# Gate-matrix pipeline of the expert phase unrolled per token tile on the Scalar and Vector engines, with deferred stage stores and two waits moved on the Tensor engine

A Trainium2 kernel in raw Bass, reviewed for correctness before it was run.

## The reference

~~~python
import jax
import jax.numpy as jnp
from jax import lax
import numpy as np
D_MODEL = 1024
BATCH = 1
SEQ = 512
DEPTH = 1
HEAD_DIM = 64
A_HEADS = 4
IDX_HEADS = 8
IDX_DIM = 32
DSA_TOPK_MAX = 256
B_HEADS = 4
B_KV_HEADS = 2
WINDOW = 128
C_HEADS = 4
MOBA_BLOCK = 256
MOBA_TOPK = 3
MOBA_Q_CHUNK = 64
D_HEADS = 4
Q_BLOCK = 128
N_BRANCH = 4
BRANCH_WIDTH = 4 * HEAD_DIM
PEER_HEADS = 8
N_KEYS = 128
N_EXPERTS = N_KEYS * N_KEYS
PEER_QDIM = 128
PEER_TOPK = 16
PEER_CHUNK = 128
LN_EPS = 1e-5
NEG_INF = -1e30
DEEPNORM_ALPHA = (2 * DEPTH) ** 0.25
DEEPNORM_BETA = (8 * DEPTH) ** -0.25
IN_WIDTHS = (
    A_HEADS * HEAD_DIM, HEAD_DIM, HEAD_DIM,
    IDX_HEADS * IDX_DIM, IDX_DIM, IDX_HEADS,
    B_HEADS * HEAD_DIM, B_KV_HEADS * HEAD_DIM, B_KV_HEADS * HEAD_DIM,
    C_HEADS * HEAD_DIM, C_HEADS * HEAD_DIM, C_HEADS * HEAD_DIM,
    D_HEADS * HEAD_DIM, D_HEADS * HEAD_DIM, D_HEADS * HEAD_DIM,
    N_BRANCH * D_MODEL,
)
IN_COLS = sum(IN_WIDTHS)
V_COLUMN_GROUPS = (2, 8, 11, 14)
kernel_name = 'hybrid_dsa_swa_moba_stickbreak_peer'
def layer_norm(x, g, b):
    xf = x.astype(jnp.float32)
    mu = jnp.mean(xf, axis=-1, keepdims=True)
    var = jnp.mean(jnp.square(xf - mu), axis=-1, keepdims=True)
    return ((xf - mu) * lax.rsqrt(var + LN_EPS)).astype(g.dtype) * g + b
def alibi_slopes():
    n = A_HEADS + B_HEADS + C_HEADS
    s = 2.0 ** (-8.0 * jnp.arange(1, n + 1, dtype=jnp.float32) / n)
    return s[0::3], s[1::3], s[2::3]
def dsa_attention(q, k, v, q_idx, k_idx, w_idx, slopes):
    bn, s_len = q.shape[:2]
    n_sel = min(DSA_TOPK_MAX, s_len // 4)
    pos_k = jnp.arange(s_len)
    idx_scale = (IDX_DIM * IDX_HEADS) ** -0.5
    k_idx32 = k_idx.astype(jnp.float32)
    k32 = k.astype(jnp.float32)
    v32 = v.astype(jnp.float32)
    gather = jax.vmap(lambda t, ix: t[ix])
    def block(i):
        t0 = i * Q_BLOCK
        pos_q = t0 + jnp.arange(Q_BLOCK)
        qi = lax.dynamic_slice_in_dim(q_idx, t0, Q_BLOCK, 1).astype(jnp.float32)
        wi = lax.dynamic_slice_in_dim(w_idx, t0, Q_BLOCK, 1).astype(jnp.float32)
        qa = lax.dynamic_slice_in_dim(q, t0, Q_BLOCK, 1).astype(jnp.float32)
        rel = jax.nn.relu(jnp.einsum('bqhd,bsd->bqhs', qi, k_idx32))
        score = jnp.einsum('bqhs,bqh->bqs', rel, wi) * idx_scale
        score = jnp.where(pos_k[None, :] <= pos_q[:, None], score, -jnp.inf)
        _, sel = lax.top_k(score, n_sel)
        valid = sel <= pos_q[None, :, None]
        kg = gather(k32, sel)
        vg = gather(v32, sel)
        logits = jnp.einsum('bqhd,bqnd->bhqn', qa, kg) * (HEAD_DIM ** -0.5)
        dist = (pos_q[None, :, None] - sel).astype(jnp.float32)
        logits = logits - slopes[None, :, None, None] * dist[:, None]
        logits = jnp.where(valid[:, None], logits, NEG_INF)
        p = jax.nn.softmax(logits, axis=-1)
        return jnp.einsum('bhqn,bqnd->bqhd', p, vg)
    out = lax.map(block, jnp.arange(s_len // Q_BLOCK))
    return jnp.moveaxis(out, 0, 1).reshape(bn, s_len, A_HEADS * HEAD_DIM)
def swa_sink_attention(q, k, v, sinks, slopes):
    bn, s_len = q.shape[:2]
    w = WINDOW
    nb = s_len // w
    grp = B_HEADS // B_KV_HEADS
    qb = q.astype(jnp.float32).reshape(bn, nb, w, B_KV_HEADS, grp, HEAD_DIM)
    kb = k.astype(jnp.float32).reshape(bn, nb, w, B_KV_HEADS, HEAD_DIM)
    vb = v.astype(jnp.float32).reshape(bn, nb, w, B_KV_HEADS, HEAD_DIM)
    shift = lambda t: jnp.pad(t, ((0, 0), (1, 0), (0, 0), (0, 0), (0, 0)))[:, :-1]
    kk = jnp.concatenate([shift(kb), kb], axis=2)
    vv = jnp.concatenate([shift(vb), vb], axis=2)
    logits = jnp.einsum('bnqkgd,bnskd->bnkgqs', qb, kk) * (HEAD_DIM ** -0.5)
    i = jnp.arange(w)[:, None]
    j = jnp.arange(2 * w)[None, :]
    dist = w + i - j
    band = (dist >= 0) & (dist < WINDOW)
    has_prev = jnp.arange(nb)[:, None, None] > 0
    valid = band[None] & (has_prev | (j >= w)[None])
    sl = slopes.reshape(B_KV_HEADS, grp)[:, :, None, None]
    logits = logits - sl * dist.astype(jnp.float32)
    logits = jnp.where(valid[None, :, None, None], logits, NEG_INF)
    sink = jnp.broadcast_to(sinks.astype(jnp.float32).reshape(B_KV_HEADS, grp, 1, 1), logits.shape[:-1] + (1,))
    p = jax.nn.softmax(jnp.concatenate([logits, sink], axis=-1), axis=-1)[..., :-1]
    o = jnp.einsum('bnkgqs,bnskd->bnqkgd', p, vv)
    return o.reshape(bn, s_len, B_HEADS * HEAD_DIM)
def moba_attention(q, k, v, slopes):
    bn, s_len, nh, hd = q.shape
    nblk = -(-s_len // MOBA_BLOCK)
    s_pad = nblk * MOBA_BLOCK
    n_top = min(MOBA_TOPK, nblk - 1)
    pad = ((0, 0), (0, s_pad - s_len), (0, 0), (0, 0))
    kp = jnp.pad(k.astype(jnp.float32), pad)
    vp = jnp.pad(v.astype(jnp.float32), pad)
    k_blk = kp.reshape(bn, nblk, MOBA_BLOCK, nh, hd).transpose(0, 3, 1, 2, 4)
    v_blk = vp.reshape(bn, nblk, MOBA_BLOCK, nh, hd).transpose(0, 3, 1, 2, 4)
    k_mean = jnp.mean(k_blk, axis=3)
    scale = hd ** -0.5
    offs = jnp.arange(MOBA_BLOCK)
    gather = jax.vmap(jax.vmap(lambda tb, ix: tb[ix]))
    def chunk(i):
        t0 = i * MOBA_Q_CHUNK
        pos_q = t0 + jnp.arange(MOBA_Q_CHUNK)
        own = t0 // MOBA_BLOCK
        qc = lax.dynamic_slice_in_dim(q, t0, MOBA_Q_CHUNK, 1).astype(jnp.float32)
        k_own = lax.dynamic_slice_in_dim(kp, own * MOBA_BLOCK, MOBA_BLOCK, 1)
        v_own = lax.dynamic_slice_in_dim(vp, own * MOBA_BLOCK, MOBA_BLOCK, 1)
        pos_own = own * MOBA_BLOCK + offs
        lo = jnp.einsum('bqhd,bshd->bhqs', qc, k_own) * scale
        lo = lo - slopes[:, None, None] * (pos_q[:, None] - pos_own[None, :]).astype(jnp.float32)
        lo = jnp.where(pos_own[None, :] <= pos_q[:, None], lo, NEG_INF)
        if n_top == 0:
            p_own = jax.nn.softmax(lo, axis=-1)
            return jnp.einsum('bhqs,bshd->bqhd', p_own, v_own)
        gate = jnp.einsum('bqhd,bhnd->bhqn', qc, k_mean)
        gate = jnp.where(jnp.arange(nblk) < own, gate, -jnp.inf)
        _, sel = lax.top_k(gate, n_top)
        ks = gather(k_blk, sel)
        vs = gather(v_blk, sel)
        pos_sel = sel[..., None] * MOBA_BLOCK + offs
        ls = jnp.einsum('bqhd,bhqnsd->bhqns', qc, ks) * scale
        ls = ls - slopes[None, :, None, None, None] * (pos_q[None, None, :, None, None] - pos_sel).astype(jnp.float32)
        ls = jnp.where((sel < own)[..., None], ls, NEG_INF)
        ls = ls.reshape(bn, nh, MOBA_Q_CHUNK, n_top * MOBA_BLOCK)
        p = jax.nn.softmax(jnp.concatenate([ls, lo], axis=-1), axis=-1)
        p_sel = p[..., :n_top * MOBA_BLOCK].reshape(bn, nh, MOBA_Q_CHUNK, n_top, MOBA_BLOCK)
        p_own = p[..., n_top * MOBA_BLOCK:]
        return (jnp.einsum('bhqns,bhqnsd->bqhd', p_sel, vs)
                + jnp.einsum('bhqs,bshd->bqhd', p_own, v_own))
    out = lax.map(chunk, jnp.arange(s_len // MOBA_Q_CHUNK))
    return jnp.moveaxis(out, 0, 1).reshape(bn, s_len, nh * hd)
def stick_breaking_attention(q, k, v):
    bn, s_len, nh, hd = q.shape
    k32 = k.astype(jnp.float32)
    v32 = v.astype(jnp.float32)
    pos_k = jnp.arange(s_len)
    scale = hd ** -0.5
    def block(i):
        t0 = i * Q_BLOCK
        pos_q = t0 + jnp.arange(Q_BLOCK)
        qb = lax.dynamic_slice_in_dim(q, t0, Q_BLOCK, 1).astype(jnp.float32)
        z = jnp.einsum('bqhd,bshd->bhqs', qb, k32) * scale
        strict = pos_k[None, :] < pos_q[:, None]
        log_keep = jnp.where(strict, jax.nn.log_sigmoid(-z), 0.0)
        log_after = lax.cumsum(log_keep, axis=3, reverse=True) - log_keep
        a = jnp.where(strict, jnp.exp(jax.nn.log_sigmoid(z) + log_after), 0.0)
        return jnp.einsum('bhqs,bshd->bqhd', a, v32)
    out = lax.map(block, jnp.arange(s_len // Q_BLOCK))
    return jnp.moveaxis(out, 0, 1).reshape(bn, s_len, nh * hd)
def token_mixer_sublayer(x, w_in, w_branch, w_out, sinks, slopes_a, slopes_b, slopes_c):
    bn, s_len, _ = x.shape
    proj = x @ w_in
    offsets = [int(o) for o in np.cumsum(IN_WIDTHS)[:-1]]
    (qa, ka, va, qi, ki, wi, qb, kb, vb, qc, kc, vc, qd, kd, vd, g) = jnp.split(proj, offsets, axis=-1)
    hd = lambda t, h: t.reshape(bn, s_len, h, HEAD_DIM)
    y_a = dsa_attention(hd(qa, A_HEADS), ka, va, qi.reshape(bn, s_len, IDX_HEADS, IDX_DIM), ki, wi, slopes_a)
    y_b = swa_sink_attention(hd(qb, B_HEADS), hd(kb, B_KV_HEADS), hd(vb, B_KV_HEADS), sinks, slopes_b)
    y_c = moba_attention(hd(qc, C_HEADS), hd(kc, C_HEADS), hd(vc, C_HEADS), slopes_c)
    y_d = stick_breaking_attention(hd(qd, D_HEADS), hd(kd, D_HEADS), hd(vd, D_HEADS))
    ys = jnp.stack([y_a, y_b, y_c, y_d], axis=2)
    branches = jnp.einsum('bsnc,ncd->bsnd', ys, w_branch)
    gates = jax.nn.sigmoid(g.reshape(bn, s_len, N_BRANCH, D_MODEL).astype(jnp.float32))
    merged = jnp.sum(gates * branches, axis=2)
    return merged @ w_out
def peer_ffn(x, wq, subkeys, u, v):
    bn, s_len, d = x.shape
    t_len = bn * s_len
    xt = x.reshape(t_len, d)
    q = (xt @ wq).astype(jnp.float32).reshape(t_len, PEER_HEADS, 2, PEER_QDIM // 2)
    sub = jnp.einsum('thpd,hpkd->thpk', q, subkeys.astype(jnp.float32))
    s_top, i_top = lax.top_k(sub, PEER_TOPK)
    cand = s_top[:, :, 0, :, None] + s_top[:, :, 1, None, :]
    sc, ci = lax.top_k(cand.reshape(t_len, PEER_HEADS, PEER_TOPK * PEER_TOPK), PEER_TOPK)
    i1 = jnp.take_along_axis(i_top[:, :, 0], ci // PEER_TOPK, axis=-1)
    i2 = jnp.take_along_axis(i_top[:, :, 1], ci % PEER_TOPK, axis=-1)
    eid = (i1 * N_KEYS + i2).reshape(t_len, PEER_HEADS * PEER_TOPK)
    gate = jax.nn.softmax(sc, axis=-1).reshape(t_len, PEER_HEADS * PEER_TOPK)
    n_chunks = t_len // PEER_CHUNK
    def chunk(args):
        xc, ec, gc = args
        ug = u[ec]
        h = jax.nn.gelu(jnp.einsum('cd,ced->ce', xc, ug).astype(jnp.float32), approximate=False)
        return jnp.einsum('ce,ced->cd', gc * h, v[ec])
    out = lax.map(chunk, (xt.reshape(n_chunks, PEER_CHUNK, d),
                          eid.reshape(n_chunks, PEER_CHUNK, -1),
                          gate.reshape(n_chunks, PEER_CHUNK, -1)))
    return out.reshape(bn, s_len, d)
def setup_inputs(seed: int = 0) -> dict:
    key = jax.random.key(seed)
    ks = jax.random.split(key, 13)
    nrm = lambda k, shape: jax.random.normal(k, shape, jnp.float32)
    x = nrm(ks[0], (BATCH, SEQ, D_MODEL))
    bounds = np.concatenate([[0], np.cumsum(IN_WIDTHS)])
    col_scale = np.ones((IN_COLS,), np.float32)
    for gi in V_COLUMN_GROUPS:
        col_scale[bounds[gi]:bounds[gi + 1]] = DEEPNORM_BETA
    w_in = nrm(ks[1], (DEPTH, D_MODEL, IN_COLS)) * (D_MODEL ** -0.5) * jnp.asarray(col_scale)
    w_branch = nrm(ks[2], (DEPTH, N_BRANCH, BRANCH_WIDTH, D_MODEL)) * (BRANCH_WIDTH ** -0.5 * DEEPNORM_BETA)
    w_out = nrm(ks[3], (DEPTH, D_MODEL, D_MODEL)) * (D_MODEL ** -0.5 * DEEPNORM_BETA)
    attn_sinks = 0.5 * nrm(ks[4], (DEPTH, B_HEADS))
    ln1_g = 1.0 + 0.02 * nrm(ks[5], (DEPTH, D_MODEL))
    ln1_b = 0.02 * nrm(ks[6], (DEPTH, D_MODEL))
    peer_wq = nrm(ks[7], (DEPTH, D_MODEL, PEER_HEADS * PEER_QDIM)) * (D_MODEL ** -0.5)
    peer_subkeys = nrm(ks[8], (DEPTH, PEER_HEADS, 2, N_KEYS, PEER_QDIM // 2)) * ((PEER_QDIM // 2) ** -0.5)
    peer_u = nrm(ks[9], (DEPTH, N_EXPERTS, D_MODEL)) * (D_MODEL ** -0.5 * DEEPNORM_BETA)
    peer_v = nrm(ks[10], (DEPTH, N_EXPERTS, D_MODEL)) * ((PEER_HEADS * PEER_TOPK) ** -0.5 * DEEPNORM_BETA)
    ln2_g = 1.0 + 0.02 * nrm(ks[11], (DEPTH, D_MODEL))
    ln2_b = 0.02 * nrm(ks[12], (DEPTH, D_MODEL))
    return {'x': x, 'w_in': w_in, 'w_branch': w_branch, 'w_out': w_out, 'attn_sinks': attn_sinks,
            'ln1_g': ln1_g, 'ln1_b': ln1_b, 'peer_wq': peer_wq, 'peer_subkeys': peer_subkeys,
            'peer_u': peer_u, 'peer_v': peer_v, 'ln2_g': ln2_g, 'ln2_b': ln2_b}
def reference(x, w_in, w_branch, w_out, attn_sinks, ln1_g, ln1_b, peer_wq, peer_subkeys,
              peer_u, peer_v, ln2_g, ln2_b):
    slopes_a, slopes_b, slopes_c = alibi_slopes()
    h = x
    for l in range(DEPTH):
        mix = token_mixer_sublayer(h, w_in[l], w_branch[l], w_out[l], attn_sinks[l],
                                   slopes_a, slopes_b, slopes_c)
        h = layer_norm(DEEPNORM_ALPHA * h + mix, ln1_g[l], ln1_b[l])
        ffn = peer_ffn(h, peer_wq[l], peer_subkeys[l], peer_u[l], peer_v[l])
        h = layer_norm(DEEPNORM_ALPHA * h + ffn, ln2_g[l], ln2_b[l])
    return h
_drawn_inputs = setup_inputs
def setup_inputs(seed=0):
    import zlib
    import numpy as np
    out = dict(_drawn_inputs(seed))
    spreads = {}
    factors = {'attn_sinks': 8.0,
     'ln1_g': 2.697,
     'ln1_b': 2.731,
     'peer_wq': 4.89,
     'peer_subkeys': 4.872,
     'peer_u': 5.183,
     'peer_v': 4.875,
     'ln2_g': 2.827,
     'ln2_b': 2.887}
    for name, (base, spread) in spreads.items():
        noise = np.random.default_rng([zlib.crc32(name.encode()), seed]).standard_normal(out[name].shape)
        drawn = base * np.exp(spread * noise) if base else spread * noise
        out[name] = jnp.asarray(drawn.astype(out[name].dtype))
    for name, factor in factors.items():
        out[name] = (out[name] * factor).astype(out[name].dtype)
    return out
~~~

## The kernel before

This version passed the check below.

Parts that the change does not touch are left out, as marked.

~~~python
import concourse.bass as bass
from concourse import mybir
F32 = mybir.dt.float32
F32R = mybir.dt.float32r
U32 = mybir.dt.uint32
ALU = mybir.AluOpType
ACT = mybir.ActivationFunctionType
P = 128
S = 512
NT = S // P
DM = 1024
KC = DM // P
HD = 64
SCALE = HD ** -0.5
NH = 4
IH, ID = 8, 32
IDX_SCALE = (IH * ID) ** -0.5
TOPK = 128
EH, EK = 8, 16
NK = 128
ALPHA = 2.0 ** 0.25
EPS = 1e-5
BIG = 1.0e30
UNSEEN = -2.0e38
TAKEN = -3.0e38
SLOPES = [2.0 ** (-8.0 * i / 12) for i in range(1, 13)]
N_IDX = 3
N_FIRST = N_IDX + 6
N_FILL = 29
N_ATT = N_FIRST + N_FILL
N_GATE_KEPT = 16
N_MERGE = 24
U_OUT = N_ATT + N_MERGE
U_WQ = U_OUT + KC
U_EXP = U_WQ + KC
U_VAL = U_EXP + P
U_END = U_VAL + P
RAW = 4
HI_AHEAD = 3
LO_AHEAD = 2
TOK = 32
NB = S // TOK
ROUTE_UNITS = 12
BANK_EXP = N_ATT + 16
HEADS = [("C", h) for h in range(NH)] + [("D", h) for h in range(NH)] + \
        [("B", h) for h in range(NH)] + [("A", h) for h in range(NH)]
Y_SLOT = {"A": 0, "B": 2, "C": 4, "D": 6}
SET = {"C": 0, "B": 0, "D": 6, "A": 6}
SLOPE = {"A": SLOPES[0::3], "B": SLOPES[1::3], "C": SLOPES[2::3]}
V_CHUNK = {"A": 0, "C": 1, "D": 3, "B": 5}
UNITS = [("proj", s) for s in (6, 7, 9)] + [("proj", s) for s in range(6)] + \
# ... lines 52 to 55 left out
V_UNITS = {2: (9, 0), 7: (4, 1), 8: (5, 2), 13: (10, 3), 14: (11, 4), 20: (4, 5)}
QK_DONE = {"C": 7, "D": 13, "B": 20, "A": 27}
MERGE = []
# ... lines 59 to 86 left out
def peer_block(nc, xT, x_rows, w_units, u_units, v_rows, sinks, ln1_g, ln1_b, subk, ln2_g, ln2_b,
# ... lines 88 to 97 left out
    R = 80
# ... lines 99 to 166 left out
    ps = nc.alloc_psum_tensor("ps", [P, 8, S], F32)
    def sem(name):
        return nc.alloc_semaphore(name)
# ... lines 170 to 202 left out
    def score_bank(s):
        return ps[:, 2 + s % 2, :]
    def gate_part(quad, part):
        s = 2 + 2 * (quad % 2)
        return ps[:, s:s + 2, :].rearrange("p c (t a j) -> p (c t) a j", t=2, a=2)[:, :, part, :]
# ... lines 208 to 211 left out
    with nc.Block() as block:
        @block.sync
        def _(sp):
# ... lines 215 to 252 left out
            def load_values(m):
                for k in range(RAW):
                    load_unit(U_VAL + k, v_rows[:, bass.ds(4 * m + k, 1), :].rearrange("p a d -> p (a d)"), 4 * m)
            sp.wait_ge(gate_read, 2 + P)
            for s in range(2):
                sp.wait_ge(stage_out[s], 16 * (NB // 2 + 1))
            load_gates(0, 0, None)
            load_values(0)
# ... lines 261 to 274 left out
        def _(pool):
# ... lines 276 to 329 left out
            with pool.Fori(0, NT) as b:
                plain(8, U_EXP + ROUTE_UNITS, 28 * b)
                with pool.Fori(0, 2) as i:
                    for body in range(2):
                        for k in range(4):
                            split_lo(U_EXP + ROUTE_UNITS + 8 + 4 * body + k + LO_AHEAD, 28 * b + 8 * i)
                            for quad in (2 * k, 2 * k + 1):
                                q = 32 * b + 16 * i + 8 * body + quad
                                pool.wait_ge(match_set, q + 1)
                                pool.tensor_tensor(
                                    right[:, quad % 2, :, 0, :], match[:, quad % 2],
                                    g_hi[:, bass.ds(64 * i + 32 * body + 4 * quad, 4)].bitcast(F32)
                                    .unsqueeze(2).to_broadcast([P, 4, P]), ALU.mult).then_inc(right_set, 1)
                plain(4, U_EXP + ROUTE_UNITS + 24, 28 * b)
            plain(4, U_EXP + 124, 0)
            with pool.Fori(0, (P - 4) // 4) as i:
                plain(4, U_VAL, 4 * i)
            for k in range(4 - LO_AHEAD):
# ... lines 348 to 351 left out
        def _(act):
            def split_hi(n, in_loop=0):
                act.wait_ge(raw_in[n % RAW], 4 * in_loop + 16 * (n // RAW + 1))
                if n >= RAW:
                    act.wait_ge(unit_done, in_loop + n - RAW + 1)
                act.activation(w_hi[:, n % RAW, :], raw[:, n % RAW, :], ACT.Copy).then_inc(hi_done, 1)
            def projected(n):
                kind, k = UNITS[n]
                act.wait_ge(unit_done, n + 1)
                act.activation(projT[:, k, :] if kind == "proj" else gates[:, k, :], ps[:, n % 2, :], ACT.Copy)\
                    .then_inc(bank_read, 1)
            def v_to_tokens(n):
                i = plan["v", n][0]
                act.wait_ge(tp_full, i + 1)
                act.activation(v_tok[:, V_UNITS[n][1]], ps[:, 4 + i % 2, :].rearrange("p (t c) -> p t c", t=NT),
                               ACT.Copy).then_inc(tp_read_act, 1)
            def relu_scores(first):
                for s in range(first, first + 4):
# ... lines 370 to 372 left out
                    n = (s // IH + 2) * P
                    act.activation(tmp[:, s % 2, :n], score_bank(s)[:, :n], ACT.Relu, scale=IDX_SCALE)\
                        .then_inc(relu_done, 1)
            def exponents(u, half):
                kind, h = HEADS[u]
                if kind != "D":
                    su = softmax_index(u)
                    act.wait_ge(nbias_set, 2 * su + half + 1)
                    for t in (2 * half, 2 * half + 1):
                        n, o = keys_of(kind, t)[1], row_at(kind, t)
                        act.activation(row[u % 2][:, o:o + n], row[u % 2][:, o:o + n], ACT.Exp, scale=SCALE,
                                       bias=nbias[:, u % 2, t:t + 1], accum_out=rsum[:, u % 2, t:t + 1])\
                            .then_inc(exp_done, 1)
# ... lines 386 to 402 left out
            def weights(u, half):
                kind, _ = HEADS[u]
                for i in (2 * half, 2 * half + 1):
                    idx, _by, _n = plan["u", u, i]
                    if kind != "D":
                        n = (S - i * P) if kind != "B" else min(2, NT - i) * P
                        act.wait_ge(tp_full, idx + 1)
                        act.activation(colw[:, col_at(i):col_at(i) + n], ps[:, 4 + idx % 2, i * P:i * P + n],
                                       ACT.Copy).then_inc(tp_read_act, 1)
                    else:
                        kt = keys_scored(u, i)
# ... lines 414 to 422 left out
            for c in range(0, KC, 2):
                act.wait_ge(x_in[c // 2], 16)
                act.activation(tok_hi[:, c:c + 2, :], x_raw[:, c:c + 2, :], ACT.Copy).then_inc(x_hi, 1)
            for n in range(1, HI_AHEAD):
                split_hi(n)
            act.wait_ge(const_in, 16)
            for n in range(N_FIRST):
                unit(n)
                if n == N_IDX - 1:
                    act.wait_ge(bank_read, N_IDX)
                    for r in range(0, P, ID):
                        act.dma_start(projT[r:r + ID, 8, :], projT[HD:HD + ID, 9, :]).then_inc(kidx_in, 16)
                if n == N_IDX:
                    v_to_tokens(2)
                if n >= N_IDX:
                    relu_scores(4 * (n - N_IDX))
            v_to_tokens(7)
            v_to_tokens(8)
            for u in range(-1, 16):
                for half in range(2):
# ... lines 443 to 445 left out
                    if u >= 0:
                        weights(u, half)
                        if n - 1 in V_UNITS and n - 1 >= N_FIRST:
                            v_to_tokens(n - 1)
                        if n < N_ATT:
                            unit(n)
            act.wait_ge(pv_done, 16)
            for p in range(8):
                act.wait_ge(y_set, p + 1)
                s = Y_SLOT[HEADS[2 * p][0]] + p % 2
                act.activation(y_hi[:, s, :], y[:, s, :], ACT.Copy).then_inc(y_hi_set, 1)
            late = 0
            for k, (kind, c) in enumerate(MERGE):
# ... lines 459 to 462 left out
                if kind == "gate":
                    act.wait_ge(unit_done, n + 1)
                    act.wait_ge(merge_step, 4 * (c // 4 - NH) + 1)
                    act.activation(gates[:, c - 16, :], ps[:, late % 2, :], ACT.Sigmoid).then_inc(bank_read, 1)
                    late += 1
                elif c + 1 < NH:
# ... lines 469 to 472 left out
            act.wait_ge(sk_in, 32)
            act.activation(sk_hi[:], sk_raw[:], ACT.Copy).then_inc(sk_hi_set, 1)
            def root(t, var_sem, std_sem):
                act.wait_ge(var_sem, t + 1)
                act.activation(stdev[:, t:t + 1], var_eps[:, t:t + 1], ACT.Sqrt).then_inc(std_sem, 1)
            def hT_high(t):
                act.wait_ge(hT_full, t + 1)
                act.activation(tok_hi[:, :, t * P:(t + 1) * P],
                               ps[:, 2 * t:2 * t + 2, :].rearrange("p a (c q) -> p (a c) q", c=4), ACT.Copy)\
                    .then_inc(hT_hi, 1)
            root(0, var_set, std_set)
# ... lines 484 to 490 left out
            root(3, var_set, std_set)
            hT_high(2)
            hT_high(3)
            for h in range(EH):
                n = U_WQ + h
                if h >= 1:
                    split_hi(n + HI_AHEAD)
                act.wait_ge(unit_done, n + 1)
                act.activation(q_hi[:, h, :], ps[:, h, :], ACT.Copy).then_inc(q_hi_set, 1)
            for f in range(16):
                act.wait_ge(sub_full, f + 1)
                act.activation(sub[:, f // 4, S * (f % 4):S * (f % 4) + S], ps[:, 2 + f % 4, :], ACT.Copy)\
                    .then_inc(sub_set, 1)
            def expert_unit(j, in_loop, first=False, before=lambda: None):
                n = U_EXP + j
                split_hi(n + HI_AHEAD, in_loop)
                before()
                act.wait_ge(unit_done, in_loop + n + 1)
                if not first or j >= 2:
                    act.wait_ge(gelu_out[j % 2], 8 * in_loop + 16 * (j // 2))
                act.activation(gelu_t[:, j % 2, :], ps[:, j % 2, :], ACT.Gelu).then_inc(bank_read, 1)
                act.wait_ge(bank_read, in_loop + BANK_EXP + j + 1)
                act.dma_start(gelu_d[bass.ds(in_loop + j, 1)].rearrange("a p t -> p (a t)"), gelu_t[:, j % 2, :])\
                    .then_inc(gelu_out[j % 2], 16)
            def right_low(b, i, body, k):
                for quad in (2 * k, 2 * k + 1):
                    act.wait_ge(match_set, 32 * b + 16 * i + 8 * body + quad + 1)
                    for t in range(4):
                        last = act.activation(right[:, quad % 2, t, 1, :], match[:, quad % 2, t, :], ACT.Copy,
                                              scale=g_lo[:, bass.ds(64 * i + 32 * body + 4 * quad + t, 1)].bitcast(F32))
                    last.then_inc(right_lo_set, 1)
            for s in range(2):
                act.sem_inc(stage_out[s], 16)
            for k in range(4):
                expert_unit(k, 0, first=True)
            with act.Fori(0, ROUTE_UNITS // 4 - 1) as i:
                for k in range(4):
                    expert_unit(4 + k, 4 * i)
            with act.Fori(0, NT) as b:
                for k in range(4):
                    expert_unit(ROUTE_UNITS + k, 28 * b)
                act.wait_ge(gexp_in, b + 1)
                act.activation(pick[:, 2, :], pick[:, 2, :], ACT.Exp).then_inc(gexp_done, 1)
                for k in range(4, 8):
                    expert_unit(ROUTE_UNITS + k, 28 * b)
                with act.Fori(0, 2) as i:
                    for body in range(2):
                        for k in range(4):
                            expert_unit(ROUTE_UNITS + 8 + 4 * body + k, 28 * b + 8 * i,
                                        before=lambda: right_low(b, i, body, k))
                            if k == 0:
                                act.wait_ge(stage_out[body], 32 * b + 16 * i + 16)
                            for quad in (2 * k, 2 * k + 1):
                                act.wait_ge(gate_full, 32 * b + 16 * i + 8 * body + quad + 3)
                                act.activation(
                                    stage[body][:, :, 4 * quad:4 * quad + 4].rearrange("p j t -> p t j"),
                                    gate_part(quad, 0), ACT.Copy).then_inc(high_out, 1)
                        act.wait_ge(gate_read, 32 * b + 16 * i + 8 * body + 8 + 2)
                        act.dma_start(gate_d[bass.ds(4 * b + 2 * i + body, 1)].rearrange("a p j t -> p (a j t)"),
                                      stage[body][:].rearrange("p j t -> p (j t)")).then_inc(stage_out[body], 16)
                for k in range(4):
                    expert_unit(ROUTE_UNITS + 24 + k, 28 * b)
            for k in range(4):
                expert_unit(124 + k, 0)
            def gh_high(j, in_loop):
                act.wait_ge(gh_set, in_loop + j + 1)
                act.wait_ge(unit_done, in_loop + U_VAL + j - 3)
                act.activation(gh_hi[:, j % 4, :], gh[:, j % 2, :], ACT.Copy).then_inc(gh_hi_set, 1)
            gh_high(0, 0)
            gh_high(1, 0)
            with act.Fori(0, (P - 4) // 4) as i:
                for k in range(4):
                    split_hi(U_VAL + k + HI_AHEAD, 4 * i)
                    gh_high(k + 2, 4 * i)
            split_hi(U_END - 1)
            for j in (P - 2, P - 1):
                gh_high(j, 0)
            for t in range(NT):
                root(t, var2_set, std2_set)
        @block.vector
        def _(dve):
            step = [0]
            def link(ins):
                step[0] += 1
                ins.then_inc(dve_step, 1)
# ... lines 576 to 608 left out
            def scores(u, half):
                kind, h = HEADS[u]
                s0 = 24 + 4 * u + 2 * half
                if kind != "D":
# ... lines 613 to 618 left out
                    for i in range(2):
# ... lines 620 to 623 left out
                        dve.tensor_tensor_reduce(
                            out=row[u % 2][:, o:o + n], in0=score_bank(s0 + i)[:, :n], in1=b, scale=1.0,
                            scalar=-3.0e38, op0=ALU.add, op1=ALU.max, accum_out=mx[:, u % 2, t:t + 1])\
                            .then_inc(score_read, 1)
                    dve.wait_ge(score_read, 4 * u + 2 * half + 2)
                    two = slice(2 * half, 2 * half + 2)
                    if kind == "B":
                        ins = dve.tensor_scalar(nbias[:, u % 2, two], mx[:, u % 2, two], sink8[:, h:h + 1], -SCALE,
# ... lines 632 to 646 left out
            def scores_end(u, half):
                kind, h = HEADS[u]
                if kind != "D":
                    su = softmax_index(u)
                    two = slice(2 * half, 2 * half + 2)
                    dve.wait_ge(exp_done, 4 * su + 2 * half + 2)
                    if kind == "B":
# ... lines 654 to 689 left out
            for u in range(-1, 16):
                for half in range(2):
                    if u + 1 < 16:
                        scores(u + 1, half)
                    if u >= 0:
                        weights(u, half)
                    if half == 1 and u >= 2 and u % 2 == 0:
                        store_y(u // 2 - 1)
                    if u >= 0:
# ... lines 699 to 712 left out
            for c in range(KC):
                for k, n in enumerate((2, 3, 1, 0)):
# ... lines 715 to 720 left out
                    else:
                        dve.wait_ge(bank_read, N_ATT + 4 * (c - NH) + n + 1)
                    slot = (4 * c + n) % 16
                    dve.tensor_tensor(prod[n][:], ps[:, 2 + n, :], gates[:, slot, :], ALU.mult).then_inc(dve_step, 1)
# ... lines 725 to 736 left out
            def norm(t, full, var_sem, std_sem, done):
                if t < NT - 1:
                    dve.wait_ge(full[0], t + 1)
                else:
                    dve.wait_ge(unit_done, full[1])
                z, one = x_tok[:, t, :], slice(t, t + 1)
                link(dve.scalar_tensor_tensor(
                    z.rearrange("p (a n) -> p a n", a=2), z.rearrange("p (a n) -> p a n", a=2), ALPHA,
# ... lines 745 to 788 left out
            ROUTE_STEPS = 18
            def route(b):
# ... lines 791 to 798 left out
                settled(dve.tensor_copy(cand[:].rearrange("p h a c -> p (h a c)"),
                                        sub[:, bass.ds(b, 1), :].rearrange("p a n -> p (a n)")))
                for h, p in halves:
                    ins = dve.max(s_top[:, h, p, 0:8], work[:, h, p, :])
# ... lines 803 to 843 left out
                                              ALU.is_equal))
                    settled(dve.tensor_tensor(cand[:], cand[:],
                                              i_top[:, :, p, :].unsqueeze(2).to_broadcast([P, EH, EK, EK]), ALU.mult))
                    ins = dve.tensor_reduce(pick[:, p, :], hot, mybir.AxisListType.X, ALU.add)
                    if p == 0:
                        settled(ins)
                dve.wait_ge(gexp_done, b + 1)
                g = pick[:, 2, :].rearrange("p (h k) -> p h k", h=EH)
                settled2(dve.tensor_reduce(g_sum[:, 0, :], g, mybir.AxisListType.X, ALU.add), b, 1)
                settled2(dve.reciprocal(g_sum[:, 1, :], g_sum[:, 0, :]), b, 2)
                dve.tensor_tensor(g, g, g_sum[:, 1, :].unsqueeze(2).to_broadcast([P, EH, EK]), ALU.mult)\
                    .then_inc(pick_set, 1)
                assert n_step[0] == ROUTE_STEPS, n_step[0]
                dve.wait_ge(pickT_full, b + 1)
                dve.tensor_copy(i_T[:], ps[:, 6, 0:2 * P].rearrange("p (a t) -> p a t", a=2))
                dve.tensor_copy(g_hi[:], ps[:, 6, 2 * P:3 * P]).then_inc(pickT_set, 1)
                dve.wait_ge(pickT_set, 2 * b + 1)
                dve.tensor_tensor(g_lo[:], ps[:, 6, 2 * P:3 * P], g_hi[:].bitcast(F32), ALU.subtract)\
                    .then_inc(pickT_set, 1)
                dve.wait_ge(pickT_set, 2 * b + 2)
                dve.sem_inc(route_seen, 1)
            def settled2(ins, b, k):
                ins.then_inc(gsum_step, 1)
                dve.wait_ge(gsum_step, 2 * b + k)
            def mark(b, i, body, quad):
                q = 32 * b + 16 * i + 8 * body + quad
                tok = bass.ds(64 * i + 32 * body + 4 * quad, 4)
                keys = iota[:].unsqueeze(1).to_broadcast([P, 4, P])
                s = quad % 2
                dve.wait_ge(gate_full, q + 1)
                dve.tensor_tensor(match[:, s], keys, i_T[:, 1, tok].unsqueeze(2).to_broadcast([P, 4, P]),
                                  ALU.is_equal).then_inc(match_set, 1)
                dve.tensor_tensor(left[:, s], keys, i_T[:, 0, tok].unsqueeze(2).to_broadcast([P, 4, P]),
                                  ALU.is_equal).then_inc(left_set, 1)
            def add_low(b, i, body, quad):
                q = 32 * b + 16 * i + 8 * body + quad
                four = stage[body][:, :, 4 * quad:4 * quad + 4].rearrange("p j t -> p t j")
                dve.wait_ge(high_out, q + 1)
                dve.tensor_tensor(four, gate_part(quad, 1), four, ALU.add).then_inc(gate_read, 1)
            dve.sem_inc(gate_read, 2)
            dve.wait_ge(sub_set, 16)
            with dve.Fori(0, NT) as b:
                route(b)
                with dve.Fori(0, 2) as i:
                    for body in range(2):
                        for quad in range(10):
                            if quad < 8:
                                mark(b, i, body, quad)
                            if quad >= 2:
                                add_low(b, i, body, quad - 2)
            def gate_times_gelu(j, k, m, first=False):
                slot = (k // 4) % 2
                if k % 4 == 0:
                    dve.wait_ge(gate_back[slot], m)
                    dve.wait_ge(gelu_back[slot], m)
                dve.tensor_tensor(gh[:, k % 2, :].rearrange("p (b t) -> p b t", b=NB),
                                  gate_in[slot][:, :, k % 4, :],
                                  gelu_in[slot][:, k % 4, :].rearrange("p (b t) -> p b t", b=NB), ALU.mult)\
                    .then_inc(gh_set, 1)
                dve.wait_ge(gh_hi_set, j + 1)
                dve.tensor_tensor(gh_lo[:, k % 4, :], gh[:, k % 2, :], gh_hi[:, k % 4, :].bitcast(F32),
                                  ALU.subtract).then_inc(gh_lo_set, 1)
            with dve.Fori(0, P // 8) as i:
                for k in range(8):
                    gate_times_gelu(8 * i + k, k, 16 * i + 16)
            ffn = ((ffn_full, U_END), var2_set, std2_set, norm2_set)
            dve.wait_ge(ln2_in, 32)
            for t in range(NT):
                norm(t, *ffn)
                if t >= 1:
                    plus_b(t - 1, ln2_bt, scaled2_set, out_set)
            last_tile(ln2_gt, ln2_bt, out_set)
        @block.tensor
        def _(pe):
# ... lines 918 to 921 left out
            def project(n, bank, in_loop=0):
                pe.wait_ge(lo_done, in_loop + n + 1)
                s = n % RAW
                for c in range(KC):
                    if n == 0 and c % 2 == 0:
                        pe.wait_ge(x_lo, c // 2 + 1)
                    cols = slice(c * P, (c + 1) * P)
                    last = three(ps[:, bank, :], w_hi[:, s, cols], w_lo[:, s, cols], tok_hi[:, c, :], tok_lo[:, c, :],
                                 c == 0, c == KC - 1)
                last.then_inc(unit_done, 1)
            def att_unit(n):
                if n >= 2:
                    pe.wait_ge(bank_read, n - 1)
                project(n, n % 2)
            def tp_bank(what):
# ... lines 937 to 941 left out
            def v_to_tokens(n):
                bank = tp_bank(("v", n))
                pe.wait_ge(bank_read, n + 1)
                for t in range(NT):
                    last = pe.transpose(bank[:, t * P:(t + 1) * P], projT[:, V_UNITS[n][0], t * P:(t + 1) * P], ident[:])
# ... lines 947 to 954 left out
            def index_scores(first):
                pe.wait_ge(kidx_in, 4 * 16)
                for s in range(first, first + 4):
                    t, h = s // IH + 1, s % IH
                    rows = slice(ID * (h % 4), ID * (h % 4) + ID)
                    score_free(s)
                    pe.matmul(score_bank(s)[:, :(t + 1) * P], projT[rows, 6 + h // 4, t * P:(t + 1) * P],
                              projT[rows, 8, :(t + 1) * P], start=True, stop=True).then_inc(score_full, 1)
            def scores(u, half):
                kind, h = HEADS[u]
                pe.wait_ge(bank_read, QK_DONE[kind])
                if kind == "B":
                    rows, q_slot, k_slot = slice(HD * (h // 2), HD * (h // 2) + HD), h % 2, 2
                else:
                    rows, q_slot = slice(HD * (h % 2), HD * (h % 2) + HD), SET[kind] + h // 2
                    k_slot = SET[kind] + 2 + (0 if kind == "A" else h // 2)
                q, k = projT[rows, q_slot, :], projT[rows, k_slot, :]
# ... lines 972 to 999 left out
            def outputs(u):
                kind, h = HEADS[u]
                rows = slice(HD * (h % 2), HD * (h % 2) + HD)
                bank = ps[rows, 6 + (u // 2) % 2, :]
                if u >= 4 and u % 2 == 0:
                    pe.wait_ge(y_set, u // 2 - 1)
                if kind == "D":
                    pe.wait_ge(weight_exp, 4 * (u - 4) + 4)
                else:
                    pe.wait_ge(tp_read_act, plan["u", u, 3][2])
                chunk = V_CHUNK[kind] + (h // 2 if kind in "CD" else 0)
                c0 = {"A": 0, "B": HD * (h // 2)}.get(kind, HD * (h % 2))
                v = v_tok[:, chunk, :, c0:c0 + HD]
                if kind == "B":
                    for t in range(NT):
                        for kt in range(max(t - 1, 0), t + 1):
                            o = col_at(kt) + (t - kt) * P
                            last = pe.matmul(bank[:, t * P:(t + 1) * P], v[:, kt, :], colw[:, o:o + P],
                                             start=kt == max(t - 1, 0), stop=kt == t)
                else:
                    for kt in range(NT):
                        o, n = col_at(kt), S - kt * P
                        last = pe.matmul(bank[:, kt * P:S], v[:, kt, :], colw[:, o:o + n],
                                         start=kt == 0, stop=kt == NT - 1)
                last.then_inc(pv_done, 1)
            for n in range(N_FIRST):
                att_unit(n)
                if n == 0:
                    pe.wait_ge(consts, 1)
                if n == N_IDX:
                    v_to_tokens(2)
                if n >= N_IDX:
                    index_scores(4 * (n - N_IDX))
            v_to_tokens(7)
            v_to_tokens(8)
            for u in range(-1, 16):
                for half in range(2):
                    n = N_FIRST + 2 * u + half
                    if half == 0 and u >= 1:
                        outputs(u - 1)
                    if u + 1 < 16:
                        scores(u + 1, half)
                    if u >= 0:
                        weights(u, half)
                        if n - 1 in V_UNITS and n - 1 >= N_FIRST:
                            v_to_tokens(n - 1)
                        if n < N_ATT:
                            att_unit(n)
            outputs(15)
            late = 0
            for k, (kind, c) in enumerate(MERGE):
                n = N_ATT + k
                if kind == "gate":
                    pe.wait_ge(bank_read, N_ATT + late - 1 if late >= 1 else N_ATT)
                    project(n, late % 2)
                    late += 1
                    continue
                pe.wait_ge(lo_done, n + 1)
                for i, b in enumerate((2, 3, 1, 0)):
# ... lines 1059 to 1062 left out
                    for c2 in range(2):
                        g = 2 * b + c2
                        cols = slice(g * P, (g + 1) * P)
                        last = three(ps[:, 2 + b, :], w_hi[:, n % RAW, cols], w_lo[:, n % RAW, cols],
                                     y_hi[:, g, :], y_lo[:, g, :], c2 == 0, c2 == 1)
                    last.then_inc(unit_done if i == 3 else branch_full, 1)
            def add_tile(n, t, l_hi, l_lo, start, stop):
                s = n % RAW
                tile_ = slice(t * P, (t + 1) * P)
                h = [(ps[:, 2 * t + a, :], w_hi[:, s, a * S:a * S + S], w_lo[:, s, a * S:a * S + S]) for a in range(2)]
                for o, wh, wl in h:
# ... lines 1074 to 1097 left out
            def project_half(n, bank, half):
                if half == 0:
                    pe.wait_ge(lo_done, n + 1)
                tokens = slice(half * S // 2, (half + 1) * S // 2)
                for c in range(KC):
                    cols = slice(c * P, (c + 1) * P)
                    last = three(ps[:, bank, tokens], w_hi[:, n % RAW, cols], w_lo[:, n % RAW, cols],
                                 tok_hi[:, c, tokens], tok_lo[:, c, tokens], c == 0, c == KC - 1)
                if half == 1:
                    last.then_inc(unit_done, 1)
            pe.wait_ge(bank_read, N_ATT + 16)
            for c in range(RAW):
                pe.wait_ge(lo_done, U_OUT + c + 1)
                pe.wait_ge(m_set, c + 1)
                for t in ((0, 3, 1, 2) if c == 0 else range(NT)):
                    if c == 0 and t == 1:
                        pe.wait_ge(merge_step, 4 * (KC - 1) + 1)
                    last = add_tile(U_OUT + c, t, m_hi[:, c, :], m_lo[:, c, :], c == 0, False)
                last.then_inc(unit_done, 1)
            last_units(U_OUT + RAW, lambda k: pe.wait_ge(m_set, RAW + k + 1),
                       lambda k: (m_hi[:, RAW + k, :], m_lo[:, RAW + k, :]), mix_full,
                       lambda t: transpose_h(t - 2) if t >= 2 else None)
            pe.wait_ge(hT_lo, 2)
            for k in range(RAW):
# ... lines 1122 to 1133 left out
            for f in range(16):
# ... lines 1135 to 1137 left out
                for a in range(2):
                    h = 2 * (f % 4) + a
                    tile_ = slice(t * P, (t + 1) * P)
                    last = three(ps[:, 2 + f % 4, 2 * NK * a:2 * NK * a + 2 * NK], q_hi[:, h, tile_], q_lo[:, h, tile_],
                                 sk_hi[:, h, :], sk_lo[:, h, :], True, True)
                last.then_inc(sub_full, 1)
            def expert_unit(j, in_loop, first=False):
                if not first:
                    pe.wait_ge(bank_read, in_loop + BANK_EXP + j - 1)
                project(U_EXP + j, j % 2, in_loop)
            pe.sem_inc(gate_full, 2)
            for k in range(1, 4):
                expert_unit(k, 0, first=k < 2)
            with pe.Fori(0, ROUTE_UNITS // 4 - 1) as i:
                for k in range(4):
                    expert_unit(4 + k, 4 * i)
            pe.wait_ge(sub_set, 16)
            with pe.Fori(0, NT) as b:
                for k in range(8):
                    expert_unit(ROUTE_UNITS + k, 28 * b)
                pe.wait_ge(pick_set, b + 1)
                for k in range(3):
                    last = pe.transpose(ps[:, 6, k * P:(k + 1) * P], pick[:, k, :], ident[:])
                last.then_inc(pickT_full, 1)
                with pe.Fori(0, 2) as i:
                    for body in range(2):
                        for k in range(4):
                            expert_unit(ROUTE_UNITS + 8 + 4 * body + k, 28 * b + 8 * i)
                            for quad in (2 * k, 2 * k + 1):
                                q = 32 * b + 16 * i + 8 * body + quad
                                s = quad % 2
                                pe.wait_ge(left_set, q + 1)
                                pe.wait_ge(right_set, q + 1)
                                pe.wait_ge(right_lo_set, q + 1)
                                pe.wait_ge(gate_read, q + 1)
                                for t in range(4):
                                    last = pe.matmul(ps[:, 2 + 2 * s + t // 2, (t % 2) * 2 * P:(t % 2 + 1) * 2 * P],
                                                     left[:, s, t], right[:, s, t].rearrange("p a j -> p (a j)"),
                                                     start=True, stop=True)
                                last.then_inc(gate_full, 1)
                for k in range(4):
                    expert_unit(ROUTE_UNITS + 24 + k, 28 * b)
            for k in range(4):
                expert_unit(124 + k, 0)
            def value_unit(j, in_loop, start=False):
                n = U_VAL + j
                pe.wait_ge(lo_done, in_loop + n + 1)
                pe.wait_ge(gh_lo_set, in_loop + j + 1)
                for t in range(NT):
                    last = add_tile(n, t, gh_hi[:, j % 4, :], gh_lo[:, j % 4, :], start, False)
                last.then_inc(unit_done, 1)
            pe.wait_ge(bank_read, BANK_EXP + P)
            pe.wait_ge(gate_read, 2 + P)
            for k in range(4):
                value_unit(k, 0, start=k == 0)
            with pe.Fori(0, P // 4 - 2) as i:
                for k in range(4):
                    value_unit(4 + k, 4 * i)
            last_units(U_END - RAW, lambda k: pe.wait_ge(gh_lo_set, P - RAW + k + 1),
                       lambda k: (gh_hi[:, k, :], gh_lo[:, k, :]), ffn_full, lambda t: None)
def _unit(w):
    return w.reshape(KC, P, P).transpose(1, 0, 2).reshape(P, DM)
def kernel(x, w_in, w_branch, w_out, attn_sinks, ln1_g, ln1_b, peer_wq, peer_subkeys,
           peer_u, peer_v, ln2_g, ln2_b):
    import numpy as np
    import concourse.bacc as bacc
    from concourse.bass_utils import run_bass_kernel_spmd
    a = {k: np.asarray(v) for k, v in dict(
        x=x, w_in=w_in, w_branch=w_branch, w_out=w_out, sinks=attn_sinks, ln1_g=ln1_g, ln1_b=ln1_b,
        wq=peer_wq, subk=peer_subkeys, u=peer_u, v=peer_v, ln2_g=ln2_g, ln2_b=ln2_b).items()}
    names = ["qa", "ka", "va", "qi", "ki", "wi", "qb", "kb", "vb", "qc", "kc", "vc", "qd", "kd", "vd", "g"]
    widths = [256, 64, 64, 256, 32, 8, 256, 128, 128, 256, 256, 256, 256, 256, 256, 4 * DM]
    ends = np.cumsum(widths)
    w = {n: a["w_in"][0][:, e - m:e] for n, m, e in zip(names, widths, ends)}
    def two(n):
        return [w[n][:, :P], w[n][:, P:]]
    cat = lambda *p: np.concatenate(p, axis=1)
    gate = [w["g"][:, (g % 4) * DM + (g // 4) * P:(g % 4) * DM + (g // 4) * P + P] for g in range(32)]
    qb = w["qb"].reshape(DM, 2, 2, HD).transpose(0, 2, 1, 3).reshape(DM, 256)
# ... lines 1217 to 1244 left out
    args = [nc.dram_tensor(k, v.shape, F32, kind="ExternalInput").ap() for k, v in arrays.items()]
    args.append(nc.dram_tensor("gelu_d", (P, P, S), F32, kind="Internal").ap())
    args.append(nc.dram_tensor("gate_d", (NB, P, P, TOK), F32, kind="Internal").ap())
    args.append(nc.dram_tensor("out", (S, DM), F32, kind="ExternalOutput").ap())
# ... lines 1249 to 1252 left out
~~~

## The change

The inner two-trip loops that build the gate matrix are unrolled on ScalarE and VectorE, so the mark and add-low pipeline runs through all 32 quads of a token tile without draining after every eight. Each stage buffer is now stored after the first expert unit of the next body, so ScalarE no longer stops at the end of a body for VectorE to finish. TensorE waits for the constants only just before its first transpose. It also starts the value phase on the PSUM banks that free earliest, leaving the two expert banks for last.

~~~diff
--- before.py
+++ after.py
@@ -511,15 +511,20 @@
                 act.activation(gelu_t[:, j % 2, :], ps[:, j % 2, :], ACT.Gelu).then_inc(bank_read, 1)
                 act.wait_ge(bank_read, in_loop + BANK_EXP + j + 1)
                 act.dma_start(gelu_d[bass.ds(in_loop + j, 1)].rearrange("a p t -> p (a t)"), gelu_t[:, j % 2, :])\
                     .then_inc(gelu_out[j % 2], 16)
-            def right_low(b, i, body, k):
+            def right_low(b, body, k):
                 for quad in (2 * k, 2 * k + 1):
-                    act.wait_ge(match_set, 32 * b + 16 * i + 8 * body + quad + 1)
+                    act.wait_ge(match_set, 32 * b + 8 * body + quad + 1)
                     for t in range(4):
+                        tok = TOK * body + 4 * quad + t
                         last = act.activation(right[:, quad % 2, t, 1, :], match[:, quad % 2, t, :], ACT.Copy,
-                                              scale=g_lo[:, bass.ds(64 * i + 32 * body + 4 * quad + t, 1)].bitcast(F32))
+                                              scale=g_lo[:, tok:tok + 1].bitcast(F32))
                     last.then_inc(right_lo_set, 1)
+            def store_gates(b, body):
+                act.wait_ge(gate_read, 32 * b + 8 * body + 8 + 2)
+                act.dma_start(gate_d[bass.ds(4 * b + body, 1)].rearrange("a p j t -> p (a j t)"),
+                              stage[body % 2][:].rearrange("p j t -> p (j t)")).then_inc(stage_out[body % 2], 16)
             for s in range(2):
                 act.sem_inc(stage_out[s], 16)
             for k in range(4):
                 expert_unit(k, 0, first=True)
@@ -532,24 +537,23 @@
                 act.wait_ge(gexp_in, b + 1)
                 act.activation(pick[:, 2, :], pick[:, 2, :], ACT.Exp).then_inc(gexp_done, 1)
                 for k in range(4, 8):
                     expert_unit(ROUTE_UNITS + k, 28 * b)
-                with act.Fori(0, 2) as i:
-                    for body in range(2):
-                        for k in range(4):
-                            expert_unit(ROUTE_UNITS + 8 + 4 * body + k, 28 * b + 8 * i,
-                                        before=lambda: right_low(b, i, body, k))
-                            if k == 0:
-                                act.wait_ge(stage_out[body], 32 * b + 16 * i + 16)
-                            for quad in (2 * k, 2 * k + 1):
-                                act.wait_ge(gate_full, 32 * b + 16 * i + 8 * body + quad + 3)
-                                act.activation(
-                                    stage[body][:, :, 4 * quad:4 * quad + 4].rearrange("p j t -> p t j"),
-                                    gate_part(quad, 0), ACT.Copy).then_inc(high_out, 1)
-                        act.wait_ge(gate_read, 32 * b + 16 * i + 8 * body + 8 + 2)
-                        act.dma_start(gate_d[bass.ds(4 * b + 2 * i + body, 1)].rearrange("a p j t -> p (a j t)"),
-                                      stage[body][:].rearrange("p j t -> p (j t)")).then_inc(stage_out[body], 16)
-                for k in range(4):
+                for body in range(4):
+                    for k in range(4):
+                        expert_unit(ROUTE_UNITS + 8 + 4 * body + k, 28 * b, before=lambda: right_low(b, body, k))
+                        if k == 0:
+                            if body >= 1:
+                                store_gates(b, body - 1)
+                            act.wait_ge(stage_out[body % 2], 32 * b + 16 * (body // 2) + 16)
+                        for quad in (2 * k, 2 * k + 1):
+                            act.wait_ge(gate_full, 32 * b + 8 * body + quad + 3)
+                            act.activation(
+                                stage[body % 2][:, :, 4 * quad:4 * quad + 4].rearrange("p j t -> p t j"),
+                                gate_part(quad, 0), ACT.Copy).then_inc(high_out, 1)
+                expert_unit(ROUTE_UNITS + 24, 28 * b)
+                store_gates(b, 3)
+                for k in range(1, 4):
                     expert_unit(ROUTE_UNITS + 24 + k, 28 * b)
             for k in range(4):
                 expert_unit(124 + k, 0)
             def gh_high(j, in_loop):
@@ -864,34 +868,32 @@
                 dve.sem_inc(route_seen, 1)
             def settled2(ins, b, k):
                 ins.then_inc(gsum_step, 1)
                 dve.wait_ge(gsum_step, 2 * b + k)
-            def mark(b, i, body, quad):
-                q = 32 * b + 16 * i + 8 * body + quad
-                tok = bass.ds(64 * i + 32 * body + 4 * quad, 4)
+            def mark(b, quad):
+                q = 32 * b + quad
+                tok = slice(4 * quad, 4 * quad + 4)
                 keys = iota[:].unsqueeze(1).to_broadcast([P, 4, P])
                 s = quad % 2
                 dve.wait_ge(gate_full, q + 1)
                 dve.tensor_tensor(match[:, s], keys, i_T[:, 1, tok].unsqueeze(2).to_broadcast([P, 4, P]),
                                   ALU.is_equal).then_inc(match_set, 1)
                 dve.tensor_tensor(left[:, s], keys, i_T[:, 0, tok].unsqueeze(2).to_broadcast([P, 4, P]),
                                   ALU.is_equal).then_inc(left_set, 1)
-            def add_low(b, i, body, quad):
-                q = 32 * b + 16 * i + 8 * body + quad
-                four = stage[body][:, :, 4 * quad:4 * quad + 4].rearrange("p j t -> p t j")
-                dve.wait_ge(high_out, q + 1)
+            def add_low(b, quad):
+                place = 4 * (quad % 8)
+                four = stage[quad // 8 % 2][:, :, place:place + 4].rearrange("p j t -> p t j")
+                dve.wait_ge(high_out, 32 * b + quad + 1)
                 dve.tensor_tensor(four, gate_part(quad, 1), four, ALU.add).then_inc(gate_read, 1)
             dve.sem_inc(gate_read, 2)
             dve.wait_ge(sub_set, 16)
             with dve.Fori(0, NT) as b:
                 route(b)
-                with dve.Fori(0, 2) as i:
-                    for body in range(2):
-                        for quad in range(10):
-                            if quad < 8:
-                                mark(b, i, body, quad)
-                            if quad >= 2:
-                                add_low(b, i, body, quad - 2)
+                for quad in range(P // 4 + 2):
+                    if quad < P // 4:
+                        mark(b, quad)
+                    if quad >= 2:
+                        add_low(b, quad - 2)
             def gate_times_gelu(j, k, m, first=False):
                 slot = (k // 4) % 2
                 if k % 4 == 0:
                     dve.wait_ge(gate_back[slot], m)
@@ -1023,11 +1025,10 @@
                                          start=kt == 0, stop=kt == NT - 1)
                 last.then_inc(pv_done, 1)
             for n in range(N_FIRST):
                 att_unit(n)
-                if n == 0:
+                if n == N_IDX:
                     pe.wait_ge(consts, 1)
-                if n == N_IDX:
                     v_to_tokens(2)
                 if n >= N_IDX:
                     index_scores(4 * (n - N_IDX))
             v_to_tokens(7)
@@ -1182,12 +1183,13 @@
             def value_unit(j, in_loop, start=False):
                 n = U_VAL + j
                 pe.wait_ge(lo_done, in_loop + n + 1)
                 pe.wait_ge(gh_lo_set, in_loop + j + 1)
-                for t in range(NT):
+                for t in ((3, 2, 1, 0) if start else range(NT)):
+                    if start and t == 0:
+                        pe.wait_ge(bank_read, BANK_EXP + P)
                     last = add_tile(n, t, gh_hi[:, j % 4, :], gh_lo[:, j % 4, :], start, False)
                 last.then_inc(unit_done, 1)
-            pe.wait_ge(bank_read, BANK_EXP + P)
             pe.wait_ge(gate_read, 2 + P)
             for k in range(4):
                 value_unit(k, 0, start=k == 0)
             with pe.Fori(0, P // 4 - 2) as i:
~~~

## The check

The check is the build for the chip, then a run in the instruction-level simulator with its race detector on. The run must end, and the outputs must be finite and agree with the reference within bounds. The ways it can end:

A. it passes
B. a data race: two accesses to the same memory (SBUF, PSUM or DRAM) that nothing orders, a PSUM bank conflict among them
C. a semaphore race: a wait that different increments can meet, or an increment or clear that is not ordered with a wait and can change what the wait sees
D. deadlock or hang: instructions wait on each other for ever, whether the build finds the cycle, the simulator stops, or the run times out
E. NaN or inf turns up in an output or on the way
F. wrong values: finite, but they differ from the reference by more than the check allows
G. a read of memory that was never written or still holds another tile's data, or an access out of bounds
H. the build refuses the kernel: no space, an operand or instruction that the hardware rules do not allow, or a check of the builder such as low-precision accumulation
I. the chip stops the program with an error

## The review, before the run

**DVE order against ACT, PE and Pool (deadlock).** This is the largest change. DVE now runs `mark(8), add_low(6), mark(9), add_low(7), mark(10)` across a body boundary, where it used to drain first.
- At body B, k = 0, ACT's `right_low` needs `match_set` for quad 8B+1. That mark follows `add_low(8B-2)`, which needs the high copy of quad 8B-2. ACT made that copy in the previous k.
- `mark(8B+1)` waits `gate_full` ≥ 32b+8B+2, so matmul 8B-1 must be done. ACT already waited for that matmul before its last copy.
- `store_gates(b, B-1)` waits `gate_read` ≥ 32b+8(B-1)+10 = 32b+8B+2, which is `add_low(8B-1)`. That step needs only `high_out` 32b+8B, already given, and the two marks above.
- PE's quad 8B needs `gate_read` ≥ q+1, which is `add_low(8B-2)`. No cycle is found.
- At the end of a tile, `range(P // 4 + 2)` runs `add_low(30)` and `add_low(31)` without marks. `store_gates(b, 3)` therefore gets its 32b+34 before `route(b+1)` is needed.

**Counts.**
- `high_out`, `match_set`, `left_set` and `gate_read` still rise 32 per trip of b.
- ACT's `gate_full` wait, `32 * b + 8 * body + quad + 3`, is 2 initial + q + 1.
- `stage_out[s]` starts at 16 and gains 16 per store. Before body B of trip b it must hold 16 + 16(2b + B//2), which matches `32 * b + 16 * (body // 2) + 16`.
- The final value is 144 on each, as SP expects from `16 * (NB // 2 + 1)`.

**Stage buffers.**
- `store_gates` runs after all eight `add_low` of its body. ACT then writes the other stage tensor.
- Body B rewrites `stage[B % 2]` only after the `stage_out` wait. The store of body B-2 was issued at k = 0 of body B-1, so that wait can be met.
- For B = 1, the store of (b-1, 3) was issued after `expert_unit(ROUTE_UNITS + 24, 28 * b)` of the previous trip.
- At most one store per semaphore is in flight, so increments of two DMAs cannot mix.

**`match`, `left`, `right`, `g_lo`, `g_hi`, `i_T`.**
- A mark of quad q waits for matmul q-2. That matmul waited for `left_set`, `right_set` and `right_lo_set`, so both readers of `match` are finished.
- `route(b+1)` overwrites the token arrays only after `add_low(31)`. That orders it behind every Pool and ACT read through the last matmul.

**Indices.**
- `tok = TOK*body + 4*quad + t` equals the old `64*i + 32*body + 4*quad + t`.
- `gate_d` row `4*b + body` equals the old `4*b + 2*i + body`.
- DVE's `stage[quad // 8 % 2]` and `4 * (quad % 8)` match ACT's body and quad. Parity for `gate_part` is preserved, since 8 is even.
- The `before` lambda is called at once, so late binding of `body` and `k` is harmless.

**PSUM in the value phase.**
- Tiles 3, 2, 1 use banks 6–7, 4–5 and 2–3.
- `pe.wait_ge(gate_read, 2 + P)` covers the gate banks. ACT's reads are behind `high_out`, and DVE's bank 6 reads precede its last `add_low` with `pickT_set` waits. Bank 7's last visible use is the query projection, long before.
- Tile 0 uses banks 0–1 and waits `BANK_EXP + P` first.
- `gh_lo_set` ≥ 1 also requires ACT's `gh_high(0, 0)`, which follows the last gelu and its own `bank_read` wait.
- `unit_done` is on the last matmul issued, now tile 0. The Trainium skill's page on TensorE says matmuls complete in program order.

**`consts`.**
- Units 0 to 3 are plain projections. The first transpose using `ident` is `v_to_tokens(2)`, after the moved wait.
- The remaining doubt is an unseen reader that relied on `unit_done` implying `consts`. Index scores and attention scores still come after the wait.

**Build and numerics.** Arithmetic and the order of sums per element are unchanged. Unrolling replaces dynamic addresses with static ones. The loops contain more instructions and more distinct `32*b + c` waits, but the old body already had many such expressions.

**Least trusted place:** the deferred `store_gates` across body and tile boundaries, together with left-out lines that may depend on `consts` through PE.

A 88%, B 4%, C 1%, D 3%, E 0.5%, F 1.5%, G 0.5%, H 1%, I 0.5%

Forecast: A

## The result

The version passed the check.

## Why

The run shows that the whole kernel ends, races nowhere that the detector sees, and matches the reference. No run with a part left out is shown, so the reasons below come from the printed lines, and every slip named is not run.

**DVE across the old body edge.** DVE used to drain after every eight quads. It now issues `mark(b, quad)` and then `add_low(b, quad - 2)` for 32 quads without a break.
- Mark q waits `gate_full` for q + 1. With PE's initial `pe.sem_inc(gate_full, 2)`, that means matmul q-2 is done.
- Matmul q-2 had itself waited on `left_set`, `right_set` and `right_lo_set`. The `match` and `left` slots are therefore free for reuse.
- PE's matmul q needs `gate_read` of q + 1. With the initial 2, that is `add_low(q-2)`, which stands before mark q+1 in DVE's order.
- The lag of two matters. With a lag of four, mark 4 would stand before `add_low(0)` on DVE and would wait for matmul 2. PE would hold that matmul until `gate_read` reached 3, which only `add_low(0)` supplies, and the kernel would hang (not run).

**ACT against DVE.** At k = 0 of body B, with B at least 1, ACT's `right_low` waits for the mark of quad 8B+1. On DVE that mark follows `add_low(8B-2)`, which needs the high copy that ACT made in the previous body. `store_gates(b, B-1)` comes later on ACT. It waits for `add_low(8B-1)`, which stands just after mark 8B+1 on DVE and needs no further copy. The wait ends.

**Pool.** Its printed loop is unchanged and waits only for `match_set` q + 1 before each multiply. Its `split_lo` runs `LO_AHEAD` = 2 units ahead, while ACT splits `HI_AHEAD` = 3 ahead. If a low split waits for the high split of the same unit, ACT made that split one unit earlier. The body of `split_lo` is left out above.

**Stage buffers.** The store of body B-2 is issued at k = 0 of body B-1, or, when it is body 3 of the previous trip, after `expert_unit(ROUTE_UNITS + 24, 28 * b)` of that trip. `act.wait_ge(stage_out[body % 2], 32 * b + 16 * (body // 2) + 16)` at body B then requires that it has landed. For body 2 of trip b the wait asks 32b+32: 16 initial, 32b from earlier trips, and 16 from body 0. Each semaphore has at most one store in flight, and its last value is 16 + 8·16 = 144, which SP awaits. Deferring a store by two bodies, past this wait, would leave ACT at body 2 waiting for a store further down its own code (not run).

**Indices.** `place = 4 * (quad % 8)` and `stage[quad // 8 % 2]` pick the columns and buffer that ACT filled. Without the `% 8`, quads from 8 on would point past the 32 tokens of a stage (not run).

**Value phase.** Tiles 3, 2 and 1 own banks 6–7, 4–5 and 2–3, and `gate_read` at 2 + P covers the gate reads. Tile 0's wait on `bank_read` was kept. It is also implied by `gh_lo_set`, because the chain runs through `gh_high(0, 0)`, which ACT issues after its last gelu and after its own wait for `BANK_EXP + P`. The move of that wait was therefore safe on either ground.

**Constants.** Units 0 to 3 only project. In the printed lines `ident` is first read in `v_to_tokens(2)`, which follows the moved wait.

**Not settled.** The left-out lines could hold other readers that leaned on PE's early wait for `consts`; the pass says that none went wrong in this run. Whether the change saves time is not shown.

## On a chip

No chip run is shown. The gate banks read by ScalarE and VectorE at one time differ by quad parity, and reads of one parity are ordered, by `high_out` within a quad and through `gate_read` and `gate_full` between quads, which is what the Trainium skill's page on PSUM requires to avoid a bank collision. Actual timing is left open by the simulator pass.

## The review in hindsight

The forecast was right. The deciding step was to write out DVE's order at the body edge, `mark(8), add_low(6), mark(9), add_low(7), mark(10)`. The review then showed that ACT's waits on DVE there need no copy that ACT had not already made. Together with the `stage_out` sums up to 144, this closed buffer reuse and, Pool's part aside, deadlock.

There is one real gap. The heading of the first item names Pool, but the text traces only DVE, ACT and PE. PE's matmul also waits on `right_set`, which Pool raises, so Pool's wait on `match_set` and its split-ahead distance belonged in the argument. The printed Pool loop and the values of `LO_AHEAD` and `HI_AHEAD` would have closed it as far as the printed lines go, since the body of `split_lo` is left out.

The review saw that `gh_lo_set` already orders tile 0 behind the last gelu. It did not say that this makes the moved `bank_read` wait redundant, which is the stronger reason why moving that wait is harmless.

## What to carry to other kernels

When a drained inner loop is joined into one longer pipeline, write each engine's order across the old edge and check that no wait needs, through the other engines' own waits, work that stands later on its own engine. Include the engines whose code did not change. When a store is deferred, count its semaphore up to the wait that lets its buffer be overwritten, and check that the store is issued before that wait on the same engine. When a wait is moved later, look for the first read or write that it guards, for work on other engines that leaned on it, and for another semaphore chain that already implies it.
